# Pool-queue gather and scatter-add sequence of the expert phase: a small Pool compute instruction and the waits ahead of the indirect DMAs

A Trainium2 kernel in raw Bass, reviewed for correctness before it was run.

## The reference

~~~python
import math
import jax, jax.numpy as jnp
from jax import lax
import numpy as np
D_MODEL = 1024
BATCH = 1
SEQ = 256
DEPTH = 2
DEC_BATCH = 8
DEC_SEQ = 8
PAST_LEN = 2048
PAGE_SIZE = 128
CHUNK = 128
D_A = D_MODEL // 2
CH_A = 128
G_A = D_A // CH_A
D_B = D_MODEL // 2
EXPAND_B = 128
H_B = D_B // EXPAND_B
DK_B = EXPAND_B
DV_B = D_B // H_B
HGRN_CHUNK = 64
SPLITS = [D_A, D_A, D_B, D_B, D_B, D_B, D_MODEL, D_MODEL]
IN_COLS = sum(SPLITS)
D_FF = ((8 * D_MODEL // 3 + 127) // 128) * 128
N_EXPERTS = 8
TOP_K = 2
N_DENSE = (DEPTH + 1) // 2
N_MOE = DEPTH // 2
EPS = 1e-6
kernel_name = "gmlp_hgrn2_gated_hybrid_step"
def rms_norm(x, g):
    xf = x.astype(jnp.float32)
    y = xf * lax.rsqrt(jnp.mean(xf * xf, axis=-1, keepdims=True) + EPS)
    return (y * g.astype(jnp.float32)).astype(x.dtype)
def layer_norm(x, g, b):
    xf = x.astype(jnp.float32)
    mu = jnp.mean(xf, axis=-1, keepdims=True)
    xc = xf - mu
    y = xc * lax.rsqrt(jnp.mean(xc * xc, axis=-1, keepdims=True) + EPS)
    return (y * g.astype(jnp.float32) + b.astype(jnp.float32)).astype(x.dtype)
def chunk_spatial_gate(u, v, w_s, b_s):
    bsz, L, _ = v.shape
    n = -(-L // CHUNK)
    pad = n * CHUNK - L
    vp = jnp.pad(v, ((0, 0), (0, pad), (0, 0))).reshape(bsz, n, CHUNK, G_A, CH_A)
    w = w_s * jnp.tril(jnp.ones((CHUNK, CHUNK), w_s.dtype))
    mixed = jnp.einsum('gts,bnsgc->bntgc', w, vp) + b_s.T[None, None, :, :, None]
    mixed = mixed.reshape(bsz, n * CHUNK, D_A)[:, :L]
    return u * mixed
def hgrn2_recurrence(q, logf, k, v, s0):
    bsz, L, H, _ = q.shape
    DV = v.shape[-1]
    C = math.gcd(L, HGRN_CHUNK)
    n = L // C
    def to_chunks(t):
        return t.reshape(bsz, n, C, H, t.shape[-1]).swapaxes(0, 1)
    causal = jnp.tril(jnp.ones((C, C), bool))[None, :, :, None, None]
    def step(S, inp):
        qc, gc, kc, vc = inp
        G = jnp.cumsum(gc, axis=1)
        o_inter = jnp.einsum('bthd,bhdv->bthv', qc * jnp.exp(G), S)
        decay = jnp.exp(jnp.where(causal, G[:, :, None] - G[:, None, :], -jnp.inf))
        scores = jnp.einsum('bthd,bshd,btshd->bhts', qc, kc, decay)
        o_intra = jnp.einsum('bhts,bshv->bthv', scores, vc)
        G_last = G[:, -1]
        k_dec = kc * jnp.exp(G_last[:, None] - G)
        S = jnp.exp(G_last)[..., None] * S + jnp.einsum('bshd,bshv->bhdv', k_dec, vc)
        return S, o_inter + o_intra
    S, o = lax.scan(step, s0, (to_chunks(q), to_chunks(logf), to_chunks(k), to_chunks(v)))
    return o.swapaxes(0, 1).reshape(bsz, L, H, DV), S
def token_mixer(xn, s0, lb, w_in, ln_v_g, ln_v_b, w_spatial, b_spatial, hgrn_norm_g,
                w_branch_a, w_branch_b, w_out):
    bsz, L, _ = xn.shape
    z = xn @ w_in
    cuts = list(np.cumsum(SPLITS)[:-1])
    u, v, q, fz, iz, gz, gate_a, gate_b = jnp.split(z, cuts, axis=-1)
    u = jax.nn.gelu(u, approximate=False)
    v = layer_norm(jax.nn.gelu(v, approximate=False), ln_v_g, ln_v_b)
    a = chunk_spatial_gate(u, v, w_spatial, b_spatial)
    logf = jnp.logaddexp(jnp.log(lb), jnp.log1p(-lb) + jax.nn.log_sigmoid(fz.astype(jnp.float32)))
    kf = -jnp.expm1(logf)
    qf = jax.nn.silu(q.astype(jnp.float32))
    shp = (bsz, L, H_B, DK_B)
    o, s_new = hgrn2_recurrence(qf.reshape(shp), logf.reshape(shp), kf.reshape(shp),
                                iz.astype(jnp.float32).reshape(bsz, L, H_B, DV_B), s0)
    o = o * lax.rsqrt(jnp.mean(o * o, axis=-1, keepdims=True) + EPS)
    o = o * hgrn_norm_g.astype(jnp.float32).reshape(H_B, DV_B)
    b = o.reshape(bsz, L, D_B).astype(xn.dtype) * jax.nn.silu(gz)
    merged = jax.nn.sigmoid(gate_a) * (a @ w_branch_a) + jax.nn.sigmoid(gate_b) * (b @ w_branch_b)
    return merged @ w_out, s_new, v
def swiglu(h, w_gate, w_up, w_down):
    return (jax.nn.silu(h @ w_gate) * (h @ w_up)) @ w_down
def moe_swiglu(h, router_w, w_gate, w_up, w_down):
    logits = (h @ router_w).astype(jnp.float32)
    top_v, top_i = lax.top_k(logits, TOP_K)
    gates = jax.nn.softmax(top_v, axis=-1)
    combine = jnp.sum(jax.nn.one_hot(top_i, N_EXPERTS, dtype=jnp.float32) * gates[..., None], axis=-2)
    combine = combine.astype(h.dtype)
    out = jnp.zeros_like(h)
    for e in range(N_EXPERTS):
        out = out + combine[..., e:e + 1] * swiglu(h, w_gate[e], w_up[e], w_down[e])
    return out
def trunk(x, s_in, collect_rows, params):
    (norm_mix_g, w_in, ln_v_g, ln_v_b, w_spatial, b_spatial, lower_bounds, hgrn_norm_g,
     w_branch_a, w_branch_b, w_out, norm_ffn_g, dense_w_gate, dense_w_up, dense_w_down,
     router_w, moe_w_gate, moe_w_up, moe_w_down, final_norm_g) = params
    lb_cum = jnp.cumsum(jax.nn.softmax(lower_bounds.astype(jnp.float32), axis=0), axis=0)
    lb_all = lb_cum - lb_cum[0:1]
    h = x
    states, rows = [], []
    for l in range(DEPTH):
        mix, s_new, v = token_mixer(rms_norm(h, norm_mix_g[l]), s_in[l], lb_all[l], w_in[l],
                                    ln_v_g[l], ln_v_b[l], w_spatial[l], b_spatial[l],
                                    hgrn_norm_g[l], w_branch_a[l], w_branch_b[l], w_out[l])
        h = h + mix
        hn = rms_norm(h, norm_ffn_g[l])
        if l % 2 == 0:
            i = l // 2
            h = h + swiglu(hn, dense_w_gate[i], dense_w_up[i], dense_w_down[i])
        else:
            i = l // 2
            h = h + moe_swiglu(hn, router_w[i], moe_w_gate[i], moe_w_up[i], moe_w_down[i])
        states.append(s_new)
        if collect_rows:
            rows.append(v)
    y = rms_norm(h, final_norm_g)
    new_rows = jnp.stack(rows) if collect_rows else None
    return y, jnp.stack(states), new_rows
def setup_inputs(seed: int = 0) -> dict:
    key = jax.random.key(seed)
    ks = jax.random.split(key, 24)
    f32 = jnp.float32
    def nrm(k, shape, scale):
        return jax.random.normal(k, shape, f32) * scale
    def gain(k, shape):
        return 1.0 + 0.05 * jax.random.normal(k, shape, f32)
    return {
        "x_prompt": nrm(ks[0], (BATCH, SEQ, D_MODEL), 1.0),
        "x_sample": nrm(ks[1], (DEC_BATCH, DEC_SEQ, D_MODEL), 1.0),
        "state_hgrn": nrm(ks[2], (DEPTH, DEC_BATCH, H_B, DK_B, DV_B), 0.5),
        "norm_mix_g": gain(ks[3], (DEPTH, D_MODEL)),
        "w_in": nrm(ks[4], (DEPTH, D_MODEL, IN_COLS), D_MODEL ** -0.5),
        "ln_v_g": gain(ks[5], (DEPTH, D_A)),
        "ln_v_b": nrm(ks[6], (DEPTH, D_A), 0.02),
        "w_spatial": nrm(ks[7], (DEPTH, G_A, CHUNK, CHUNK), CHUNK ** -0.5),
        "b_spatial": gain(ks[8], (DEPTH, G_A, CHUNK)),
        "lower_bounds": nrm(ks[9], (DEPTH, D_B), 0.5),
        "hgrn_norm_g": gain(ks[10], (DEPTH, D_B)),
        "w_branch_a": nrm(ks[11], (DEPTH, D_A, D_MODEL), D_A ** -0.5),
        "w_branch_b": nrm(ks[12], (DEPTH, D_B, D_MODEL), D_B ** -0.5),
        "w_out": nrm(ks[13], (DEPTH, D_MODEL, D_MODEL), D_MODEL ** -0.5),
        "norm_ffn_g": gain(ks[14], (DEPTH, D_MODEL)),
        "dense_w_gate": nrm(ks[15], (N_DENSE, D_MODEL, D_FF), D_MODEL ** -0.5),
        "dense_w_up": nrm(ks[16], (N_DENSE, D_MODEL, D_FF), D_MODEL ** -0.5),
        "dense_w_down": nrm(ks[17], (N_DENSE, D_FF, D_MODEL), D_FF ** -0.5),
        "router_w": nrm(ks[18], (N_MOE, D_MODEL, N_EXPERTS), D_MODEL ** -0.5),
        "moe_w_gate": nrm(ks[19], (N_MOE, N_EXPERTS, D_MODEL, D_FF), D_MODEL ** -0.5),
        "moe_w_up": nrm(ks[20], (N_MOE, N_EXPERTS, D_MODEL, D_FF), D_MODEL ** -0.5),
        "moe_w_down": nrm(ks[21], (N_MOE, N_EXPERTS, D_FF, D_MODEL), D_FF ** -0.5),
        "final_norm_g": gain(ks[22], (D_MODEL,)),
    }
def reference(x_prompt, x_sample, state_hgrn, norm_mix_g, w_in, ln_v_g, ln_v_b, w_spatial,
              b_spatial, lower_bounds, hgrn_norm_g, w_branch_a, w_branch_b, w_out, norm_ffn_g,
              dense_w_gate, dense_w_up, dense_w_down, router_w, moe_w_gate, moe_w_up,
              moe_w_down, final_norm_g):
    params = (norm_mix_g, w_in, ln_v_g, ln_v_b, w_spatial, b_spatial, lower_bounds, hgrn_norm_g,
              w_branch_a, w_branch_b, w_out, norm_ffn_g, dense_w_gate, dense_w_up, dense_w_down,
              router_w, moe_w_gate, moe_w_up, moe_w_down, final_norm_g)
    s_zero = jnp.zeros((DEPTH, x_prompt.shape[0], H_B, DK_B, DV_B), jnp.float32)
    y_prompt, s_prompt, _ = trunk(x_prompt, s_zero, False, params)
    y_sample, s_sample, v_rows = trunk(x_sample, state_hgrn.astype(jnp.float32), True, params)
    new_state_hgrn_prompt = s_prompt.astype(x_prompt.dtype)
    new_state_hgrn_sample = s_sample.astype(state_hgrn.dtype)
    new_state_chunk_v_sample = v_rows
    return (y_prompt, y_sample, new_state_hgrn_prompt, new_state_hgrn_sample, new_state_chunk_v_sample)
_drawn_inputs = setup_inputs
def setup_inputs(seed=0):
    import zlib
    import numpy as np
    out = dict(_drawn_inputs(seed))
    spreads = {}
    factors = {}
    for name, (base, spread) in spreads.items():
        noise = np.random.default_rng([zlib.crc32(name.encode()), seed]).standard_normal(out[name].shape)
        drawn = base * np.exp(spread * noise) if base else spread * noise
        out[name] = __import__('jax').numpy.asarray(drawn.astype(out[name].dtype))
    for name, factor in factors.items():
        out[name] = (out[name] * factor).astype(out[name].dtype)
    return out
~~~

## The kernel before

This version passed the check below.

Parts that the change does not touch are left out, as marked.

~~~python
import concourse.bass as bass
from concourse import mybir
from contextlib import ExitStack
def hybrid_trunk_program(nc, A, OUT):
    F = mybir.dt.float32
    R = mybir.dt.float32r
    I32 = mybir.dt.int32
    U32 = mybir.dt.uint32
    ALU = mybir.AluOpType
    ACT = mybir.ActivationFunctionType
    D = A["x_prompt"].shape[2]
    TP = A["x_prompt"].shape[1]
    NSEQ, LS = A["x_sample"].shape[0], A["x_sample"].shape[1]
    T = TP + NSEQ * LS
    LAYERS = A["w_in"].shape[0]
    KD = D // 128
    DA = A["ln_v_g"].shape[1]
    H = DA // 128
    FF = A["dense_w_gate"].shape[2]
    KF = FF // 128
    NE = A["router_w"].shape[2]
    TOK = [(0, 128), (128, 128), (256, 64)]
    NT = len(TOK)
    STAT = [(t0, 0) if sz == 128 else (t0 + sz - 128, 128 - sz) for t0, sz in TOK]
    CH = 64
    NPC = TP // CH
    PAIRS = TP // 128
    EPS = 1e-6
    LEVELS = [32, 16, 8, 4, 2, 1]
    COL = {"u": 0, "v": DA, "q": 2 * DA, "forget": 3 * DA, "value": 4 * DA, "out_gate": 5 * DA,
           "gate_a": 6 * DA, "gate_b": 6 * DA + D}
    CHUNK = 2048
    AHEAD = 3
    PIECE = CHUNK // 2
    RING = 2 * AHEAD
    BANKS = 4
# ... lines 37 to 44 left out
        return w[k0 * 128:(k0 + kt) * 128, c0:c0 + cols].rearrange("(k p) n -> p k n", p=128)
    def add_chunk(key, src, kt, cols, opens, closes, by):
        nonlocal marks
        first_chunk.setdefault(key[:2], len(chunks))
        for t in opens:
            n = len(order)
            order.append((key[0], key[1], t))
            tile[order[-1]] = [n % BANKS, None, by, None, order[n - BANKS] if n >= BANKS else None]
        marks += 1
        mark_after.append(marks)
        for t in closes:
            marks += 1
            emptied[by] += 1
            tile[(key[0], key[1], t)][1] = marks
            tile[(key[0], key[1], t)][3] = emptied[by]
        if not closes:
            marks += 1
        chunks.append((src, kt, cols))
        mark_after.append(marks)
    MIX = [("forget", 0), ("forget", 1), ("q", 0), ("q", 1), ("value", 0), ("value", 1), ("v", 0), ("v", 1),
           ("u", 0), ("u", 1)] + [("gate_a", i) for i in range(4)] + [("branch_a", 0), ("branch_a", 1),
           ("out_gate", 0), ("out_gate", 1)] + [("gate_b", i) for i in range(4)] + [
           ("branch_b", 0), ("branch_b", 1)] + [("w_out", i) for i in range(4)]
    KCUT = [(0, 8), (8, 8), (16, KF - 16)]
    FFN = [(s, i) for i in range(KF // 2) for s in ("gate", "up")] + \
          [("down", 3 * i + j) for i in range(4) for j in range(3)]
    for L in range(LAYERS):
        for sec, i in MIX:
            if sec in ("value", "v"):
                add_chunk((L, sec), rows(A["w_in"][L], 4 * i, 4, COL[sec], DA), 4, DA,
                          range(NT) if i == 0 else (), () if i == 0 else range(NT), "act")
            elif sec in ("branch_a", "branch_b"):
                w = A["w_" + sec][L]
                add_chunk((L, sec), rows(w, 0, H, 512 * i, 512), H, 512,
                          range(4 * i, 4 * i + 4), range(4 * i, 4 * i + 4), "dve")
            elif sec == "w_out":
                add_chunk((L, sec), rows(A["w_out"][L], 0, KD, 256 * i, 256), KD, 256,
                          (2 * i, 2 * i + 1), (2 * i, 2 * i + 1), "dve")
            else:
                add_chunk((L, sec), rows(A["w_in"][L], 0, KD, COL[sec] + 256 * i, 256), KD, 256,
                          (2 * i, 2 * i + 1), (2 * i, 2 * i + 1), "act")
        if L % 2 == 0:
            for sec, i in FFN:
                if sec == "down":
                    k0, kt = KCUT[i % 3]
                    ts = (2 * (i // 3), 2 * (i // 3) + 1)
                    add_chunk((L, sec), rows(A["dense_w_down"][L // 2], k0, kt, 256 * (i // 3), 256), kt, 256,
                              ts if i % 3 == 0 else (), ts if i % 3 == 2 else (), "dve")
                else:
                    add_chunk((L, sec), rows(A["dense_w_" + sec][L // 2], 0, KD, 256 * i, 256), KD, 256,
                              (2 * i, 2 * i + 1), (2 * i, 2 * i + 1), "act" if sec == "gate" else "dve")
    NDENSE = len(chunks)
    assert NDENSE % AHEAD == 0
    groups = [(512 * j, min(512, FF - 512 * j)) for j in range(-(-FF // 512))]
    ECH = []
    for j, (c0, cols) in enumerate(groups):
        for s in ("gate", "up"):
            kt = CHUNK // cols
            for part in range(KD // kt):
                ECH.append((s, j, part, part * kt, kt, c0, cols))
    for j in range(KF // 2):
        ECH.append(("down", j, 0, 2 * j, 2, 0, D))
    NEC = len(ECH)
    assert NEC % AHEAD == 0
    NG = len(groups)
    closing = {(s, j): max(i for i, x in enumerate(ECH) if x[0] == s and x[1] == j)
               for s in ("gate", "up") for j in range(NG)}
    CAP = 128
    at = [-(-nc.sbuf_base // 32) * 32]
    def place(name, shape, dt=F, offset=None):
        size = 4
        for s in shape[1:]:
            size *= s
        if offset is None:
            offset = at[0]
            at[0] += -(-size // 32) * 32
        return nc.alloc_sbuf_tensor_at(name, shape, dt, offset=offset)
    raw = place("weights_raw", [128, RING, PIECE])
    whi = place("weights_high", [128, RING, PIECE], R)
    wlo = place("weights_low", [128, RING, PIECE], R)
    h = place("residual", [128, KD, T])
    m_at = at[0]
    xn = place("normed_or_merged", [128, KD, T])
    xh_at = at[0]
    xh = place("moving_high", [128, KD, T], R)
    xl_at = at[0]
    xl = place("moving_low", [128, KD, T], R)
    ident = place("identity", [128, 128])
    ones = place("ones", [128, 128])
    upper = place("upper_ones", [128, 128])
    iota = place("iota_row", [128, 128])
    lmask = place("level_masks", [128, len(LEVELS) + 1, 128], I32)
    smask = place("scan_keep", [128, T])
    bmask = place("sequence_mask", [64, NSEQ])
    own_row = place("own_row", [128, 1])
    tok_back = place("token_minus_end", [128, NT])
    r8 = place("row_spread", [LS, NSEQ * LS])
    eps_t = place("eps", [128, 1])
    NROW = 2 * LAYERS * KD + 2 * LAYERS * H
    prow = place("param_rows", [NROW, 128])
    prm = place("param_columns", [128, NROW])
    lbt = place("lower_bound_terms", [128, 5, H])
    wsp = place("spatial_raw", [128, H, 128])
    wst = place("spatial_transposed", [128, H, 128])
    wsd = place("spatial_sample", [64, H, 64])
    bsp = place("spatial_bias", [128, H, 128])
    ln_at = at[0]
    lng = place("ln_gain", [128, DA])
    lnb = place("ln_shift", [128, DA])
    sq = place("squares", [128, 2, T])
    ssum = place("square_sum", [128, T])
    rcol = place("inverse_rms", [128, NT])
    orc = place("out_inverse_rms", [128, H, NT])
    el = place("chunk_decay", [128, H, NPC + NSEQ])
    bst = place("ln_stats", [128, NT, 6])
    bag = place("ln_mean_var", [128, NT, 2])
    tmp = place("branch_product", [128, 2, T])
    cmb = place("combine", [128, NT, NE])
    slot = place("slot_of_token", [128, NT, NE])
    cslot = place("slot_now", [128, NT])
    cgate = place("gate_now", [128, NT])
    BLOCKS = -(-T // CAP)
    NMORE = (BLOCKS - 1) * NE
    full = place("more_blocks", [128, NMORE + 1], I32)
    items = place("block_items", [128, NMORE], I32)
    fullf = place("more_blocks_f", [128, 3, NMORE])
    rw = place("router", [128, KD, NE])
    region = at[0]
    def later(name, shape, dt, offset):
        return place(name, shape, dt, offset)
    W5 = 4 * H * T
    ahi = later("a_high", [128, H, T], R, region)
    alo = later("a_low", [128, H, T], R, region + W5)
    gb = later("gate_b", [128, KD, T], F, region)
    o = region + 2 * W5
    u = later("u_or_out_gate", [128, H, T], F, o); o += W5
    V = later("value", [128, NT, DA], F, o); o += 4 * NT * DA
    vn_at = o
    vn = later("v_normed", [128, NT, DA], F, o)
    o += 4 * NT * DA
    sc = later("scores", [128, PAIRS, H, 128], F, o)
    scs = later("scores_sample", [64, H, 64], F, o + 4 * PAIRS * H * 128); o += 4 * PAIRS * H * 128 + 4 * H * 64
    z_at = o
    Z = later("level_product", [128, H, T], F, o); o += W5
    e_at = o
    E = later("level_decay", [128, H, T], F, o); o += W5
    Q = later("query", [128, H, T], F, o); o += W5
    k_at = o
    K = later("key", [128, H, T], F, o); o += W5
    g_at = o
    G = later("log_decay", [128, H, T], F, o); o += W5
    kdt = later("key_decayed_tok", [128, NT, DA], F, o)
    o += 4 * NT * DA
    QE = later("query_decayed", [128, H, T], F, o); o += W5
    assert o <= nc.sbuf_usable_end, (o, nc.sbuf_usable_end)
    S12 = later("state_1_2", [128, 2, H, 128], F, e_at)
    S34 = later("state_3_4", [128, 2, H, 128], F, z_at)
    vex = later("value_by_sequence", [64, NSEQ, 128], F, k_at)
    s0 = [later(f"state_sample_{n}", [128, NSEQ, 128], F, q)
          for n, q in enumerate((g_at, vn_at, e_at, vn_at + 4 * NT * DA))]
    bhi = later("b_high", [128, H, T], R, k_at)
    blo = later("b_low", [128, H, T], R, g_at)
    xt = later("x_rows", [128, NT, D], F, z_at)
    fh = later("hidden_high", [128, KF, T], R, region)
    fl = later("hidden_low", [128, KF, T], R, region + 4 * KF * T)
    o = region + 8 * KF * T
    sg = later("silu_gate", [128, 2, T], F, o)
    hf = later("hidden", [128, 2, T], F, o + 8 * T)
    assert o + 16 * T <= nc.sbuf_usable_end
    o = region
    acc = later("sum_rows", [128, NT, D], F, o); o += 4 * NT * D
    hn = later("normed_rows", [128, NT, D], F, o); o += 4 * NT * D
    He = later("expert_hidden", [128, FF], F, o); o += 4 * FF
    heh = later("expert_hidden_high", [128, KF, CAP], R, o); o += 4 * KF * CAP
    hel = later("expert_hidden_low", [128, KF, CAP], R, o); o += 4 * KF * CAP
    assert o <= nc.sbuf_usable_end
    xeh = later("expert_in_high", [128, KD, CAP], R, xh_at)
    xel = later("expert_in_low", [128, KD, CAP], R, xl_at)
    sge = later("expert_silu", [128, 2, 512], F, xh_at + 4 * KD * CAP)
    assert 8 * KD * CAP + 4 * NT * CAP <= 4 * KD * T and 4 * T + 8 * D <= 4 * KD * T
    pick = later("pick", [128, NT, CAP], F, xh_at + 8 * KD * CAP)
    xrow = later("expert_rows", [128, D], F, m_at)
    Y = later("expert_out", [128, D], F, m_at + 4 * D)
    lo_ = xl_at + 4 * KD * CAP
    lg = later("logits", [128, NT, 8], F, lo_)
    top = later("top_values", [128, NT, 8], F, lo_ + 96)
    topi = later("top_indices", [128, NT, 8], U32, lo_ + 192)
    topf = later("top_indices_f", [128, NT, 8], F, lo_ + 288)
    m1 = later("first_mask", [128, NT, 8], F, lo_ + 384)
    m2 = later("second_mask", [128, NT, 8], F, lo_ + 480)
    mk = later("chosen", [128, NT, 8], F, lo_ + 576)
# ... lines 236 to 245 left out
    HN = nc.dram_tensor("normed_rows_kept", (T + CAP, D), F, kind="Internal").ap()
    SUM = nc.dram_tensor("sum_rows_kept", (T + CAP, D), F, kind="Internal").ap()
    ctx = ExitStack()
    bank = [ctx.enter_context(nc.psum_tensor(f"bank{i}", [128, 512], F)) for i in range(8)]
    def sem(name):
        return ctx.enter_context(nc.semaphore(name))
# ... lines 252 to 361 left out
    y_ready = sem("expert_out_ready")
    y_added = sem("expert_out_added")
    acc_in = [sem(f"sum_rows_in_{t}") for t in range(NT)]
    sum_psum = sem("residual_rows_psum")
# ... lines 366 to 372 left out
    MB = mark_after[-1]
    OUTS = [(t, hf_) for t in range(NT) for hf_ in range(2)]
    DOWN_BANK = 6
    KEEP_AT, CHOOSE_AT, INDEX_AT = 1, 1, 2
    LAST_TURN, ROWS_TURN = 1, 3
    NKEEP = 3
    ROW_BANK = [0, 1, 2, 3, 5, 6]
    NO = len(OUTS)
# ... lines 381 to 404 left out
    NLEV = len(LEVELS)
    GATES_AT, KEYS_AT, SUMS_AT, DECAYS_AT, DIAGONAL_AT, TURN_AT, SCORES_AT, LN_AT, MIX_AT = 2, 3, 4, 5, 6, 7, 7, 8, 10
    STATES_AT, OUT_AT, SAMPLE_AT, ONORM_AT, B_AT = 14, 15, 16, 20, 21
    SCORES = PAIRS + 1
    NSCORE = sum(SCORES if lv <= LS // 2 else PAIRS for lv in [0] + LEVELS)
# ... lines 410 to 416 left out
    P_MIX, P_FFN, P_LB, P_HG = 0, LAYERS * KD, 2 * LAYERS * KD, 2 * LAYERS * KD + LAYERS * H
    block = ctx.enter_context(nc.Block())
    @block.sync
    def _(sp):
# ... lines 421 to 450 left out
        sp.wait_ge(y_out, 16 * NT)
    @block.gpsimd
    def _(pool):
        links = [0]
# ... lines 455 to 457 left out
            pool.wait_ge(pool_link, links[0])
        def layer_params(L):
            pool.dma_start(wsp[:], A["w_spatial"][L].rearrange("g t s -> t g s")).then_inc(layer_in, 16)
            pool.dma_start(bsp[:], A["b_spatial"][L].partition_broadcast(128)).then_inc(layer_in, 16)
            pool.dma_start(lng[:], A["ln_v_g"][L].partition_broadcast(128)).then_inc(layer_in, 16)
            pool.dma_start(lnb[:], A["ln_v_b"][L].partition_broadcast(128)).then_inc(layer_in, 16)
        nc.gpsimd.memset(eps_t[:], EPS).then_inc(first_ready, 1)
        nc.gpsimd.memset(ones[:], 1.0).then_inc(first_ready, 1)
        link(nc.gpsimd.memset(ident[:], 0.0))
        nc.gpsimd.affine_select(out=ident[:], in_=ident[:], compare_op=ALU.not_equal, fill=1.0, base=0,
                                pattern=[[-1, 128]], channel_multiplier=1).then_inc(first_ready, 1)
        pool.wait_ge(first_ready, 3)
        link(nc.gpsimd.affine_select(out=upper[:], in_=ones[:], compare_op=ALU.is_ge, fill=0.0, base=0,
                                     pattern=[[1, 128]], channel_multiplier=-1))
        link(nc.gpsimd.iota(iota[:], pattern=[[1, 128]], base=0, channel_multiplier=0,
                            allow_small_or_imprecise_dtypes=True))
        link(nc.gpsimd.iota(own_row[:], pattern=[[0, 1]], base=T, channel_multiplier=1,
                            allow_small_or_imprecise_dtypes=True))
        link(nc.gpsimd.iota(tok_back[:], pattern=[[128, NT]], base=-T, channel_multiplier=1,
                            allow_small_or_imprecise_dtypes=True))
        link(nc.gpsimd.memset(lmask[:], 0))
        link(nc.gpsimd.affine_select(out=lmask[:, 0, :], in_=lmask[:, 0, :], compare_op=ALU.not_equal, fill=1.0, base=0,
                                     pattern=[[-1, 128]], channel_multiplier=1))
        for n, lv in enumerate(LEVELS):
            v = lmask[:, n + 1, :].rearrange("p (b c) -> p b c", c=2 * lv)
            nb = 128 // (2 * lv)
            link(nc.gpsimd.memset(v[:, :, lv:2 * lv], 1))
            link(nc.gpsimd.affine_select(out=v, in_=v, compare_op=ALU.is_ge, fill=0.0, base=0,
                                         pattern=[[-2 * lv, nb], [0, 2 * lv]], channel_multiplier=1))
            link(nc.gpsimd.affine_select(out=v, in_=v, compare_op=ALU.is_ge, fill=0.0, base=lv - 1,
                                         pattern=[[2 * lv, nb], [0, 2 * lv]], channel_multiplier=-1))
        link(nc.gpsimd.memset(smask[:], 1.0))
        link(nc.gpsimd.memset(smask[:, 0:TP:CH], 0.0))
        link(nc.gpsimd.memset(smask[:, TP:T:LS], 0.0))
        link(nc.gpsimd.memset(bmask[:], 1.0))
        link(nc.gpsimd.affine_select(out=bmask[:], in_=bmask[:], compare_op=ALU.is_ge, fill=0.0, base=0,
                                     pattern=[[-LS, NSEQ]], channel_multiplier=1))
        link(nc.gpsimd.affine_select(out=bmask[:], in_=bmask[:], compare_op=ALU.is_ge, fill=0.0, base=LS - 1,
                                     pattern=[[LS, NSEQ]], channel_multiplier=-1))
        nc.gpsimd.tensor_copy(r8[:].rearrange("p (b t) -> p b t", t=LS),
                              ident[0:LS, 0:LS].unsqueeze(1).broadcast_to([LS, NSEQ, LS])).then_inc(consts_ready, 1)
        def load_s0(L, hd):
            pool.dma_start(s0[hd][:], A["state_hgrn"][L, :, hd].rearrange("b p v -> p b v")).then_inc(s0_in[hd], 16)
        def spread_values(L, hd):
            values = V[0:64, PAIRS, 128 * hd:128 * hd + 128]
            nc.gpsimd.tensor_tensor(vex[:], values.unsqueeze(1).broadcast_to([64, NSEQ, 128]),
                                    bmask[:].unsqueeze(2).broadcast_to([64, NSEQ, 128]), ALU.mult).then_inc(vex_ready, 1)
        layer_params(0)
        pool.dma_start(rw[:], A["router_w"][0].rearrange("(k p) e -> p k e", p=128)).then_inc(router_in, 16)
        pool.wait_ge(consts_ready, 1)
        for L in range(LAYERS):
            pool.wait_ge(layer_in, 64 * (L + 1))
            for j, (_, sz) in enumerate(TOK):
                pool.wait_ge(vn_scaled, NT * L + j + 1)
                link(nc.gpsimd.tensor_tensor(vn[0:sz, j, :], vn[0:sz, j, :], lng[0:sz], ALU.mult))
                nc.gpsimd.tensor_tensor(vn[0:sz, j, :], vn[0:sz, j, :], lnb[0:sz], ALU.add).then_inc(vn_ready, 1)
            pool.wait_ge(vn_ready, NT * (L + 1))
            pool.dma_start(OUT["v_rows"][L].rearrange("b j c -> (b j) c"), vn[0:64, PAIRS, :]).then_inc(vrow_out, 16)
            pool.wait_ge(lev_diff, NLEV * (L + 1))
            load_s0(L, 0)
            pool.wait_ge(lev_prod, NLEV * (L + 1))
            pool.wait_ge(score_psum, score_count(L, 1))
            pool.wait_ge(act_emptied, tile[(L, "value", NT - 1)][3])
            spread_values(L, 0)
            pool.wait_ge(mix_psum, H * (L + 1))
            pool.wait_ge(vrow_out, 16 * (L + 1))
            load_s0(L, 1)
            pool.wait_ge(state_ready, NPC * (L + 1))
            pool.dma_start(OUT["prompt_state"][L, 0].rearrange("h p v -> p h v"), S34[:, 1]).then_inc(pstate_out, 16)
            pool.wait_ge(o_psum, H * (L + 1))
            load_s0(L, 2)
            load_s0(L, 3)
            for hd in range(H):
                if hd + 1 < H:
                    pool.wait_ge(su_psum, H * L + hd + 1)
                    spread_values(L, hd + 1)
                pool.wait_ge(s0_ready, H * L + hd + 1)
                pool.dma_start(OUT["sample_state"][L, :, hd].rearrange("b p v -> p b v"), s0[hd][:]).then_inc(
                    s0_out[hd], 16)
            if L + 1 < LAYERS:
                pool.wait_ge(a_ready, H * (L + 1))
                layer_params(L + 1)
        for q in s0_out:
            pool.wait_ge(q, 16 * LAYERS)
        pool.wait_ge(vrow_out, 16 * LAYERS)
        pool.wait_ge(pstate_out, 16 * LAYERS)
        pool.dma_start(gfin[:], A["final_norm_g"].partition_broadcast(128)).then_inc(gfin_in, 16)
        pool.wait_ge(sum_done, NO)
        pool.dma_start(SUM[0:TP].rearrange("(t p) d -> p t d", p=128), acc[:, 0:PAIRS, :]).then_inc(y_added, 16)
        pool.dma_start(SUM[TP:T], acc[0:64, PAIRS, :]).then_inc(y_added, 16)
        pool.dma_start(SUM[T:T + CAP], acc[:, 0, :]).then_inc(y_added, 16)
        def gather(item):
            pool.wait_ge(idx_ready, item + 1)
            if not isinstance(item, int) or item:
                pool.wait_ge(xg_psum, 2 * item)
            pool.wait_ge(hn_out, 48)
            pool.indirect_dma_start(out=xrow[:], out_offset=None, in_=HN,
                                    in_offset=bass.IndirectOffsetOnAxis(ap=idx[:, 0:1], axis=0)).then_inc(xrow_in, 16)
        def scatter_add(item):
            pool.wait_ge(y_ready, 2 * item + (NO + 2))
            pool.wait_ge(y_added, 16 * item + 16 * NKEEP)
            pool.wait_ge(y_added, 16 * NKEEP)
            pool.indirect_dma_start(out=SUM, out_offset=bass.IndirectOffsetOnAxis(ap=idx_s[:, 0:1], axis=0), in_=Y[:],
                                    in_offset=None, compute_op=ALU.add).then_inc(y_added, 16)
        def extra(item, n):
            gather(item)
            scatter_add(item)
            pool.wait_ge(y_added, 16 * item + (16 * NKEEP + 16))
        gather(0)
        with pool.Fori(0, NE - 1) as e:
            gather(e + 1)
            scatter_add(e)
        scatter_add(NE - 1)
        pool.wait_ge(y_added, 16 * (NKEEP + NE))
        extra_blocks(pool, extra)
        for t, (t0, sz) in enumerate(TOK):
            pool.dma_start(acc[0:sz, t, :], SUM[t0:t0 + sz]).then_inc(acc_in[t], 16)
    @block.scalar
    def _(act):
        links = [0]
        fn = nc.scalar.activation
        def link(ins):
            links[0] += 1
            ins.then_inc(act_link, 1)
            act.wait_ge(act_link, links[0])
        def split_high(c, half):
            n = piece_width(c)
            p = 2 * c + half
            act.wait_ge(raw_full[p % RING], 16 * (p // RING + 1))
            if p >= RING:
                act.wait_ge(pe_mark, mark_after[p - RING])
            fn(whi[:, p % RING, 0:n], raw[:, p % RING, 0:n], ACT.Copy).then_inc(high_done, 1)
        def square(n, j):
            if n == 0:
                act.wait_ge(h_ready, j + 1)
            else:
                L, sec = (n - 1) // 2, ("w_out", "down")[(n - 1) % 2]
                act.wait_ge(dve_emptied, tile[(L, sec, j)][3])
            if 8 * n + j >= 2:
                act.wait_ge(summed, KD * n + j - 1)
            fn(sq[:, j % 2, :], h[:, j, :], ACT.Square).then_inc(squared, 1)
        def norm(n, parts=True):
            act.wait_ge(stat_psum, n + 1)
            if n:
                act.wait_ge(xn_ready, KD * n)
            fn(rcol[:], bank[4][:, 0:NT], ACT.Sqrt, bias=eps_t[:], scale=1.0 / D).then_inc(root_ready, 1)
            if parts:
                for j in range(KD):
                    act.wait_ge(xn_ready, KD * n + j + 1)
                    fn(xh[:, j, :], xn[:, j, :], ACT.Copy).then_inc(xh_ready, 1)
        def empties(L, sec, j, out, f, psz=128, cols=T, scale=1.0):
            b, mark = tile[(L, sec, j)][0:2]
            act.wait_ge(pe_mark, mark)
            fn(out, bank[b][0:psz, 0:cols], f, scale=scale).then_inc(act_emptied, 1)
        nc.scalar.preload_act_table(ACT.Sqrt)
        act.wait_ge(first_ready, 3)
        for j in range(KD):
            square(0, j)
        split_high(0, 0)
        split_high(0, 1)
        norm(0)
        for c in range(1, AHEAD):
            split_high(c, 0)
            split_high(c, 1)
        act.wait_ge(lb_ready, 1)
        link(fn(lbt[:, 3], lbt[:, 0], ACT.Abs))
        link(fn(lbt[:, 3], lbt[:, 3], ACT.Exp, scale=-1.0))
        fn(lbt[:, 4], lbt[:, 3], ACT.Ln, bias=1.0).then_inc(lb_exp, 1)
        for L in range(LAYERS):
            if L:
                norm(2 * L)
            for i, (sec, part) in enumerate(MIX):
                c = base(L) + i
                split_high(c + AHEAD, 0)
                if SAMPLE_AT < i <= SAMPLE_AT + H:
                    hd = i - SAMPLE_AT - 1
                    act.wait_ge(s0_ready, H * L + hd + 1)
                    if hd >= 2:
                        act.wait_ge(ostat_psum, H * L + hd - 1)
                    fn(sq[:, hd % 2, :], Q[:, hd], ACT.Square).then_inc(osq_ready, 1)
                if i == B_AT:
                    for hd in range(H):
                        act.wait_ge(b_ready, H * L + hd + 1)
                        fn(bhi[:, hd], Q[:, hd], ACT.Copy).then_inc(b_high, 1)
                if sec == "forget":
                    for j in (2 * part, 2 * part + 1):
                        empties(L, sec, j, G[:, j, :], ACT.Copy)
                elif sec == "q":
                    for j in (2 * part, 2 * part + 1):
                        empties(L, sec, j, Q[:, j, :], ACT.Silu)
                elif sec == "value" and part == 1:
                    for j, (_, sz) in enumerate(TOK):
                        empties(L, sec, j, V[0:sz, j, :], ACT.Copy, sz, DA)
                elif sec == "v" and part == 1:
                    if L:
                        act.wait_ge(vrow_out, 16 * L)
                        act.wait_ge(s0_out[1], 16 * L)
# ... lines 655 to 832 left out
    def _(dve):
# ... lines 834 to 845 left out
        def add_square(n, j):
# ... lines 847 to 851 left out
            else:
                dve.wait_ge(summed, KD * n + j)
                v.tensor_tensor(ssum[:], ssum[:], sq[:, j % 2, :], ALU.add).then_inc(summed, 1)
        def norm(n, parts=True):
            col = (P_FFN if n % 2 else P_MIX) + KD * (n // 2)
# ... lines 857 to 871 left out
        def add_residual(L, sec, j):
            b = waits_tile(L, sec, j)
            v.tensor_tensor(h[:, j, :], h[:, j, :], b[:, 0:T], ALU.add).then_inc(dve_emptied, 1)
        dve.wait_ge(prm_psum, 1)
        v.tensor_copy(prm[:], bank[7][:, 0:NROW]).then_inc(prm_ready, 1)
# ... lines 877 to 895 left out
        for L in range(LAYERS):
# ... lines 897 to 905 left out
            for i, (sec, part) in enumerate(MIX):
                c = base(L) + i
                split_low(c + AHEAD, 0)
                if sec == "branch_a":
                    for j in range(4 * part, 4 * part + 4):
                        b = waits_tile(L, sec, j)
                        dve.wait_ge(act_emptied, tile[(L, "gate_a", j)][3])
                        v.scalar_tensor_tensor(out=xn[:, j, :], in0=xn[:, j, :], scalar=1.0, in1=b[:, 0:T], op0=ALU.add,
                                               op1=ALU.mult).then_inc(dve_emptied, 1)
                if sec == "branch_b":
                    for j in range(4 * part, 4 * part + 4):
                        b = waits_tile(L, sec, j)
                        dve.wait_ge(act_emptied, tile[(L, "gate_b", j)][3])
                        v.scalar_tensor_tensor(out=tmp[:, j % 2, :], in0=gb[:, j, :], scalar=1.0, in1=b[:, 0:T], op0=ALU.add,
                                               op1=ALU.mult).then_inc(dve_emptied, 1)
                        dve.wait_ge(dve_emptied, tile[(L, sec, j)][3])
                        v.tensor_tensor(xn[:, j, :], xn[:, j, :], tmp[:, j % 2, :], ALU.add).then_inc(merged_ready, 1)
                        if j:
                            merged_low_part(j - 1)
# ... lines 925 to 938 left out
                if i == SUMS_AT:
                    dve.wait_ge(logsig_ready, L + 1)
                    if L:
                        dve.wait_ge(softplus_b, L)
                        dve.wait_ge(bound_arg, L)
                        link(v.scalar_tensor_tensor(out=Z[:], in0=Z[:], scalar=0.0, in1=QE[:], op0=ALU.max, op1=ALU.add))
                        for j in range(H):
                            link(v.tensor_scalar(Z[:, j], Z[:, j], lbt[:, 1, j:j + 1], None, ALU.add))
                    for j in range(H):
                        v.tensor_tensor_scan(G[:, j], smask[:], Z[:, j], 0.0, ALU.mult, ALU.add).then_inc(cum_ready, 1)
                if i == DECAYS_AT:
                    dve.wait_ge(cum_ready, H * (L + 1))
# ... lines 951 to 1047 left out
                if MIX_AT <= i < MIX_AT + H:
# ... lines 1049 to 1053 left out
                    link(v.tensor_tensor(t1[:, 0:TP].rearrange("p (c t) -> p c t", t=128),
                                         b[:, 0:TP].rearrange("p (c t) -> p c t", t=128),
                                         bsp[:, g].unsqueeze(1).broadcast_to([128, PAIRS, 128]), ALU.add))
                    link(v.tensor_tensor(t1[:, TP:T].rearrange("p (c t) -> p c t", t=LS),
                                         b[:, TP:T].rearrange("p (c t) -> p c t", t=LS),
                                         bsp[:, g, 0:LS].unsqueeze(1).broadcast_to([128, NSEQ, LS]), ALU.add))
                    v.tensor_tensor(u[:, g], u[:, g], t1, ALU.mult).then_inc(a_ready, 1)
                    dve.wait_ge(a_high, H * L + g + 1)
                    v.tensor_tensor(alo[:, g], u[:, g], ahi[:, g].bitcast(F), ALU.subtract).then_inc(a_low, 1)
                if i == STATES_AT:
                    for n in range(NPC):
# ... lines 1065 to 1071 left out
                        for hd in range(H):
                            ins = v.scalar_tensor_tensor(out=dst[:, hd], in0=src[:, hd], scalar=el[:, hd, n:n + 1],
                                                         in1=bank[4 + n][:, 128 * hd:128 * hd + 128],
                                                         op0=ALU.mult, op1=ALU.add)
                        ins.then_inc(state_ready, 1)
                if SAMPLE_AT <= i < SAMPLE_AT + H:
                    hd = i - SAMPLE_AT
                    dve.wait_ge(so_psum, H * L + hd + 1)
                    dve.wait_ge(o_ready, H * L + hd + 1)
                    link(v.tensor_tensor(Q[:, hd, TP:T], Q[:, hd, TP:T], bank[6][:, 0:64], ALU.add))
                    dve.wait_ge(su_psum, H * L + hd + 1)
                    st = s0[hd]
                    for b in range(NSEQ):
                        ins = v.scalar_tensor_tensor(out=st[:, b], in0=st[:, b], scalar=el[:, hd, NPC + b:NPC + b + 1],
                                                     in1=bank[4 + b // 4][:, 128 * (b % 4):128 * (b % 4) + 128],
                                                     op0=ALU.mult, op1=ALU.add)
                    ins.then_inc(s0_ready, 1)
                if i == ONORM_AT:
# ... lines 1090 to 1130 left out
        link(v.tensor_tensor(m2[:], row, topf[:, :, 1:2].broadcast_to([128, NT, NE]), ALU.is_equal))
        v.tensor_tensor(mk[:], m1[:], m2[:], ALU.add).then_inc(chosen_ready, 1)
        link(v.memset(slot[:], -1.0))
        dve.wait_ge(gap_top, 1)
        link(v.tensor_scalar(g1[:, 1], g1[:, 0], 1.0, None, ALU.add))
        link(v.reciprocal(g1[:, 2], g1[:, 1]))
        link(v.tensor_tensor(g1[:, 3], g1[:, 0], g1[:, 2], ALU.mult))
        link(v.tensor_tensor(m1[:], m1[:], g1[:, 2].unsqueeze(2).broadcast_to([128, NT, NE]), ALU.mult))
        link(v.tensor_tensor(m2[:], m2[:], g1[:, 3].unsqueeze(2).broadcast_to([128, NT, NE]), ALU.mult))
        link(v.tensor_tensor(cmb[:], m1[:], m2[:], ALU.add))
        dve.wait_ge(rank_psum, 1)
        dve.wait_ge(chosen_ready, 1)
# ... lines 1143 to 1145 left out
        link(v.tensor_copy(fullf[:, 0, 0:NE], bank[7][:, NT * NE:(NT + 1) * NE]))
        link(v.tensor_scalar(slot[:, 0:PAIRS], slot[:, 0:PAIRS], -1.0, None, ALU.add))
        v.tensor_scalar(slot[0:64, PAIRS], slot[0:64, PAIRS], -1.0, None, ALU.add).then_inc(shift_done, 1)
        def choose(item, e, shifts=1):
            dve.wait_ge(shift_done, shifts)
# ... lines 1151 to 1159 left out
        def rows_of_slots(item):
# ... lines 1161 to 1163 left out
            v.tensor_copy(gate[:], bank[DOWN_BANK][:, 1:2])
            v.tensor_tensor(idx[:], bank[DOWN_BANK][:, 0:1], own_row[:], ALU.add).then_inc(idx_ready, 1)
        def keep_rows(item):
            dve.wait_ge(idx_ready, item + 1)
            dve.wait_ge(y_added, 16 * item + 16 * NKEEP)
            v.tensor_copy(gate_s[:], gate[:])
            v.tensor_copy(idx_s[:], idx[:]).then_inc(kept, 1)
# ... lines 1171 to 1216 left out
        for n in range(1, BLOCKS - 1):
            link(v.tensor_scalar(fullf[:, 0, NE * n:NE * n + NE], fullf[:, 0, 0:NE], -float(CAP * n), None, ALU.add))
        link(v.tensor_scalar(fullf[:, 1], fullf[:, 0], float(CAP), None, ALU.is_gt))
        link(v.memset(fullf[:, 0], 1.0))
        link(v.tensor_tensor_scan(fullf[:, 2], fullf[:, 0], fullf[:, 1], 0.0, ALU.mult, ALU.add))
        link(v.tensor_tensor(fullf[:, 2], fullf[:, 2], fullf[:, 1], ALU.subtract))
        link(v.tensor_copy(full[:, 0:NMORE], fullf[:, 1]))
# ... lines 1224 to 1230 left out
        with dve.If(any_extra(dve)):
            with dve.Fori(1, BLOCKS) as b:
                dve.wait_ge(pick_ready, NE)
                dve.wait_ge(shift_done, b)
                v.tensor_scalar(slot[:], slot[:], -float(CAP), None, ALU.add).then_inc(shift_done, 1)
                with dve.Fori(0, NE) as e:
                    more, item = extra_block(dve, b * NE + e - NE)
# ... lines 1238 to 1249 left out
        def square_rows(t, sz):
            dve.wait_ge(acc_in[t], 16)
            v.tensor_tensor_reduce(out=He[0:sz, 0:D], in0=acc[0:sz, t], in1=acc[0:sz, t], scale=1.0, scalar=0.0,
                                   op0=ALU.mult, op1=ALU.add, accum_out=ssf[0:sz, t:t + 1]).then_inc(fsq_ready, 1)
        square_rows(0, TOK[0][1])
        for t, (_, sz) in enumerate(TOK):
# ... lines 1256 to 1263 left out
    def _(pe):
# ... lines 1265 to 1331 left out
        for L in range(LAYERS):
# ... lines 1333 to 1346 left out
            for i, (sec, part) in enumerate(MIX):
# ... lines 1348 to 1424 left out
                if i == OUT_AT:
                    pe.wait_ge(state_ready, NPC * (L + 1))
                    for hd in range(H):
# ... lines 1428 to 1431 left out
                        for n in range(1, NPC):
                            S = (S12 if n - 1 < 2 else S34)[:, (n - 1) % 2]
# ... lines 1434 to 1582 left out
_OUTS = {"y_prompt": (1, 256, 1024), "y_sample": (8, 8, 1024), "prompt_state": (2, 1, 4, 128, 128),
         "sample_state": (2, 8, 4, 128, 128), "v_rows": (2, 8, 8, 512)}
def kernel(**inputs):
# ... lines 1586 to 1590 left out
    for name, a in inputs.items():
        arrays["in_" + name] = np.ascontiguousarray(a)
        ins[name] = nc.dram_tensor("in_" + name, a.shape, mybir.dt.float32, kind="ExternalInput").ap()
    for name, shape in _OUTS.items():
        outs[name] = nc.dram_tensor("out_" + name, shape, mybir.dt.float32, kind="ExternalOutput").ap()
# ... lines 1596 to 1599 left out
~~~

## The change

The change puts a one-column Pool add between the register-valued semaphore waits and the indirect DMA in both `gather` and `scatter_add`. The add doubles `own_row` into a new scratch column, `pool_stamp`, which nothing reads. In `scatter_add` it takes the place of a second wait on `y_added` whose constant threshold the first wait already covers. Values, DMA order and all semaphore counts are meant to stay as they were.

~~~diff
--- before.py
+++ after.py
@@ -136,8 +136,9 @@
     lmask = place("level_masks", [128, len(LEVELS) + 1, 128], I32)
     smask = place("scan_keep", [128, T])
     bmask = place("sequence_mask", [64, NSEQ])
     own_row = place("own_row", [128, 1])
+    stamp = place("pool_stamp", [128, 1])
     tok_back = place("token_minus_end", [128, NT])
     r8 = place("row_spread", [LS, NSEQ * LS])
     eps_t = place("eps", [128, 1])
     NROW = 2 * LAYERS * KD + 2 * LAYERS * H
@@ -549,15 +550,16 @@
         def gather(item):
             pool.wait_ge(idx_ready, item + 1)
             if not isinstance(item, int) or item:
                 pool.wait_ge(xg_psum, 2 * item)
+            nc.gpsimd.tensor_tensor(stamp[:], own_row[:], own_row[:], ALU.add)
             pool.wait_ge(hn_out, 48)
             pool.indirect_dma_start(out=xrow[:], out_offset=None, in_=HN,
                                     in_offset=bass.IndirectOffsetOnAxis(ap=idx[:, 0:1], axis=0)).then_inc(xrow_in, 16)
         def scatter_add(item):
             pool.wait_ge(y_ready, 2 * item + (NO + 2))
             pool.wait_ge(y_added, 16 * item + 16 * NKEEP)
-            pool.wait_ge(y_added, 16 * NKEEP)
+            nc.gpsimd.tensor_tensor(stamp[:], own_row[:], own_row[:], ALU.add)
             pool.indirect_dma_start(out=SUM, out_offset=bass.IndirectOffsetOnAxis(ap=idx_s[:, 0:1], axis=0), in_=Y[:],
                                     in_offset=None, compute_op=ALU.add).then_inc(y_added, 16)
         def extra(item, n):
             gather(item)
~~~

## The check

The check is the build for the chip, then a run in the instruction-level simulator with its race detector on. The run must end, and the outputs must be finite and agree with the reference within bounds. The ways it can end:

A. it passes
B. a data race: two accesses to the same memory (SBUF, PSUM or DRAM) that nothing orders, a PSUM bank conflict among them
C. a semaphore race: a wait that different increments can meet, or an increment or clear that is not ordered with a wait and can change what the wait sees
D. deadlock or hang: instructions wait on each other for ever, whether the build finds the cycle, the simulator stops, or the run times out
E. NaN or inf turns up in an output or on the way
F. wrong values: finite, but they differ from the reference by more than the check allows
G. a read of memory that was never written or still holds another tile's data, or an access out of bounds
H. the build refuses the kernel: no space, an operand or instruction that the hardware rules do not allow, or a check of the builder such as low-precision accumulation
I. the chip stops the program with an error

## The review, before the run

**The removed wait, `pool.wait_ge(y_added, 16 * NKEEP)`.** `NKEEP` is 3, so it waited for 48. The wait kept above it is `16 * item + 16 * NKEEP`, which is 48 for item 0, 64 for item 1 and 160 for item 7.
- Items are never negative, so the kept wait is at least as strong on every trip of `pool.Fori(0, NE - 1)`, for the trailing `scatter_add(NE - 1)` and for every extra block.
- The three DMAs that fill `SUM` add 16 each, so 48 still means that all three have landed.
- Each scatter adds 16, and scatter e waits for 48 + 16e, so two scatter-adds are never in flight together.
- The closing wait `16 * (NKEEP + NE)` = 176 is still reached. `stamp` increments nothing, so no count moves.

**Whether the detector credits a register-valued wait.** With the constant wait gone, the first scatter after the `SUM` fill inside the loop rests on one. The old kernel already rested on such waits: `idx_ready` at `item + 1` for `idx`, `y_ready` for `Y`, and DVE's `y_added` wait in `keep_rows` before it rewrites `idx_s`. The removed constant covered none of these.

**The DMA no longer follows a wait directly.** The order is now `y_ready` wait, `y_added` wait, Pool add, DMA, all in one Pool stream. The add cannot let the DMA go ahead of waits that stand earlier in that stream. In `gather` the `hn_out` wait still stands between the add and the DMA.

**`stamp`, writes after writes.** Pool writes it in every `gather` and every `scatter_add`, with no increment and no self-wait. Between the add in `gather(e + 1)` and the one in `scatter_add(e)` only the engine's order holds.
- Both writes cover the same 128 partitions and the same column. Each Q7 core handles its own 16 partitions and takes instructions in order. The Trainium skill's GPSIMD Engine Reference describes the hazard as a read of partitions that another core wrote, and there is no such read here.
- A near precedent on DVE is `square_rows`, which throws its product into `He[0:sz, 0:D]` for each t. The call before the loop suggests back-to-back overwrites, though the loop body is not shown.
- This place deserves the least trust, because a strict detector could report two unordered writes.

**`own_row`.** Pool's iota writes it once under `link`, which waits for completion. DVE and Pool only read it afterwards, so there is neither a race nor an uninitialised read. It holds 320 + p, so the sum is finite.

**Space.** `stamp` takes 32 bytes and shifts everything after it.
- `region` was 141,728 bytes above the base and is now 141,760.
- The mixer layout adds 69,632, giving 211,392 plus the base.
- The SBUF page's 224 KiB less 16 KiB is 212,992, which leaves about 1,600 bytes less the base.
- The dense layout (61,440 past `region`) and the expert layout (58,368) are smaller. Aliases such as `xeh`, `pick` and `lo_` are relative offsets. Alignment stays at 32 bytes.

**Operand rules.** The add is fp32 SBUF to SBUF with shape [128, 1] on all three operands and touches no PSUM. It is the same builder call that the `vn` and `vex` code already uses on Pool.

**Deadlock.** No new wait exists and one redundant wait is gone. The first gather still waits only for `idx_ready` and `hn_out`. The add depends on nothing produced later.

**Numerics.** `stamp` is never read, and no data path changes.

Chances: A 0.79, B 0.11, C 0.02, D 0.02, E 0.005, F 0.01, G 0.01, H 0.03, I 0.005.

Forecast: A

## The result

The version failed with a data race.

~~~text
RaceCondition: Single-core race (core 0)
WRITE(pool_stamp_64) without proper synchronization with prior op WRITE(pool_stamp_64) which is Pool instruction #94, but this WRITE is only synchronized with Pool instructions through #87.
Prior Instruction I-1630 :  PL TensorTensor wait:S[row_of_slot_ready]>=1 out=[dt.float32@pool_stamp_64_set:[[1, 128], [1, 1]]] in=[dt.float32@own_row_63_set:[[1, 128], [1, 1]], dt.float32@own_row_63_set:[[1, 128], [1, 1]]] op=AluOpType.add 
Current Instruction I-1648 :  PL TensorTensor wait:S[expert_in_psum]>=R[Pool_tmp_1645] out=[dt.float32@pool_stamp_64_set:[[1, 128], [1, 1]]] in=[dt.float32@own_row_63_set:[[1, 128], [1, 1]], dt.float32@own_row_63_set:[[1, 128], [1, 1]]] op=AluOpType.add 
~~~

## The repair

A later version passed the same check. Against the failing version:

~~~diff
--- before.py
+++ after.py
@@ -131,19 +131,18 @@
     xl = place("moving_low", [128, KD, T], R)
     ident = place("identity", [128, 128])
     ones = place("ones", [128, 128])
     upper = place("upper_ones", [128, 128])
     iota = place("iota_row", [128, 128])
     lmask = place("level_masks", [128, len(LEVELS) + 1, 128], I32)
     smask = place("scan_keep", [128, T])
     bmask = place("sequence_mask", [64, NSEQ])
     own_row = place("own_row", [128, 1])
-    stamp = place("pool_stamp", [128, 1])
     tok_back = place("token_minus_end", [128, NT])
     r8 = place("row_spread", [LS, NSEQ * LS])
     eps_t = place("eps", [128, 1])
     NROW = 2 * LAYERS * KD + 2 * LAYERS * H
     prow = place("param_rows", [NROW, 128])
     prm = place("param_columns", [128, NROW])
     lbt = place("lower_bound_terms", [128, 5, H])
     wsp = place("spatial_raw", [128, H, 128])
     wst = place("spatial_transposed", [128, H, 128])
@@ -541,30 +540,32 @@
         for q in s0_out:
             pool.wait_ge(q, 16 * LAYERS)
         pool.wait_ge(vrow_out, 16 * LAYERS)
         pool.wait_ge(pstate_out, 16 * LAYERS)
         pool.dma_start(gfin[:], A["final_norm_g"].partition_broadcast(128)).then_inc(gfin_in, 16)
         pool.wait_ge(sum_done, NO)
         pool.dma_start(SUM[0:TP].rearrange("(t p) d -> p t d", p=128), acc[:, 0:PAIRS, :]).then_inc(y_added, 16)
         pool.dma_start(SUM[TP:T], acc[0:64, PAIRS, :]).then_inc(y_added, 16)
         pool.dma_start(SUM[T:T + CAP], acc[:, 0, :]).then_inc(y_added, 16)
+        step = pool.alloc_register("pool_step")
+        pool.reg_mov(step, 0)
         def gather(item):
             pool.wait_ge(idx_ready, item + 1)
             if not isinstance(item, int) or item:
                 pool.wait_ge(xg_psum, 2 * item)
-            nc.gpsimd.tensor_tensor(stamp[:], own_row[:], own_row[:], ALU.add)
+            pool.reg_add(step, step, 1)
             pool.wait_ge(hn_out, 48)
             pool.indirect_dma_start(out=xrow[:], out_offset=None, in_=HN,
                                     in_offset=bass.IndirectOffsetOnAxis(ap=idx[:, 0:1], axis=0)).then_inc(xrow_in, 16)
         def scatter_add(item):
             pool.wait_ge(y_ready, 2 * item + (NO + 2))
             pool.wait_ge(y_added, 16 * item + 16 * NKEEP)
-            nc.gpsimd.tensor_tensor(stamp[:], own_row[:], own_row[:], ALU.add)
+            pool.reg_add(step, step, 1)
             pool.indirect_dma_start(out=SUM, out_offset=bass.IndirectOffsetOnAxis(ap=idx_s[:, 0:1], axis=0), in_=Y[:],
                                     in_offset=None, compute_op=ALU.add).then_inc(y_added, 16)
         def extra(item, n):
             gather(item)
             scatter_add(item)
             pool.wait_ge(y_added, 16 * item + (16 * NKEEP + 16))
         gather(0)
         with pool.Fori(0, NE - 1) as e:
             gather(e + 1)
~~~

## Which parts matter

Each of these was run through the same check:

- only the part of the repair at lines 550 to 550 (from `def gather(item):`) of the failing version: failed with a data race, as before
- the repair without its part at lines 140 to 140 (from `stamp = place("pool_stamp", [128, 1])`) of the failing version: passed the check

## Why

**The fault.** The change adds this line in both `gather` and `scatter_add`:

`nc.gpsimd.tensor_tensor(stamp[:], own_row[:], own_row[:], ALU.add)`

Every execution writes the same 128 by 1 column. The instruction carries no `.then_inc(...)`, and no Pool wait covers its completion.

**The order of events.** The first write of `stamp` is in `gather(0)`, before the loop. It is the prior instruction in the report, I-1630, and it carries the wait for `row_of_slot_ready` at 1, which is `pool.wait_ge(idx_ready, item + 1)` for item 0. The second write to execute is in `gather(e + 1)` on the first trip of `pool.Fori(0, NE - 1)`, so item 1. It is I-1648, which carries `pool.wait_ge(xg_psum, 2 * item)` with a register threshold. Any later trip would already have a nearer write of `stamp` from `scatter_add`, so a report naming I-1630 as the prior write fits the first trip.

**Why the waits between do not help.** Before the second write, Pool waits for `hn_out` at 48, `idx_ready` at 2 and `xg_psum` at 2.
- `hn_out` and `idx_ready` are raised by other instructions. No increment comes from the add.
- `xg_psum` is the closest thing to a chain. The `gather(0)` DMA raises `xrow_in`, and by the names (the code between is left out) the expert input is then produced from `xrow` and `xg_psum` rises. That shows that the DMA finished. The DMA stands after the add in the Pool stream, but its completion is not the add's own completion, and the detector gives no credit for it.

The report puts this in numbers. The add is Pool instruction #94, and the second write is known to follow Pool only through #87. The detector did not take issue order on Pool as ordering these two overlapping writes.

**What cures it.** Both Pool adds become `pool.reg_add(step, step, 1)`. No SBUF write of `stamp` is left, so no pair can race. This removes the accesses themselves. It does not hide an ordering that something still needs, because nothing read `stamp`.

**What the runs of parts decide.**
- The part at line 550 is `step = pool.alloc_register("pool_step")` and `pool.reg_mov(step, 0)`. Alone it failed with a data race as before, so it only supports the replacements.
- The repair with the `stamp = place(...)` line kept passed, so the allocation and the 32-byte shift have nothing to do with the fault.
- What remains is the replacement of the two adds.
- The deleted `pool.wait_ge(y_added, 16 * NKEEP)` is not restored and the repair passes, so that deletion is not the cause.

**Not settled.** Replacing only one of the two adds was not run. By reading, replacing only the one in `scatter_add` would leave the reported pair in place. Replacing only the one in `gather` would leave the adds of successive `scatter_add` calls with the same lack of an increment. Simply deleting both adds was not run either.

Wrapping the add in `link` was not run and looks doubtful inside the loop. `links[0]` is counted in Python while the program is built, so one constant threshold would serve all trips, and increments from earlier trips could meet it.

Which Pool instruction is #87, and what made it known to Pool, is not shown.

## On a chip

By the code only the checker objects: every write puts the same value, twice `own_row`, into `stamp`, and nothing reads it, so the order of the writes cannot change any output. The Trainium skill's GPSIMD Engine Reference adds that each core serves its own 16 partitions and starts the next instruction only after its share of the last. No chip run is shown.

## The review in hindsight

The review found the right place and the right letter for it, called it the one deserving least trust, gave it 0.11, and forecast A.

The step that went wrong is resting the verdict on "Both writes cover the same 128 partitions and the same column. Each Q7 core handles its own 16 partitions and takes instructions in order." Those sentences hold, but they argue that the silicon is harmless. The check is a race detector, and whether it credits engine order for two overlapping writes was assumed. The review's own words, "a strict detector could report two unordered writes", were left open.

Visible Pool code pointed the other way. The setup writes `smask` three times in a row, and each write is wrapped in `link`, which waits for completion: `link(nc.gpsimd.memset(smask[:], 1.0))`, then `link(nc.gpsimd.memset(smask[:, 0:TP:CH], 0.0))`. The new add has no such wait.

The precedent chosen, `square_rows`, is weaker than it was made to look. It carries `.then_inc(fsq_ready, 1)`, which the new add lacks.

The review was right that the dropped wait was redundant, that the space sufficed and that no count moved. The repair passes without that wait.

## What to carry to other kernels

When a change adds a compute instruction that writes SBUF scratch memory on every trip or call, check that a wait on an increment that shows each write complete, or an explicit drain, comes before the next write. A result that nobody reads is still an access to the race detector, and issue order on one engine did not order two writes in this check. The completion of a DMA issued after the instruction did not stand in for the instruction's own completion. Judge harm on the chip and the verdict of the detector as two separate questions.
